# A change to a kernel

A Trainium2 kernel in Tile. Each change is traced through the code before it is run; then its result is given, and at the end why.

## The inputs

From the reference program:

~~~python
D_MODEL = 2048
BATCH = 1
SEQ = 256
DEPTH = 1
DEC_BATCH = 8
DEC_SEQ = 1
PAST_LEN = 2048
PAGE_SIZE = 128
GLA_HEADS = 4
GLA_DK = D_MODEL // 2
GLA_DV = D_MODEL
GLA_HK = GLA_DK // GLA_HEADS
GLA_HV = GLA_DV // GLA_HEADS
GLA_RANK = 16
GLA_GATE_NORM = 16.0
GLA_CHUNK = 64
CONV_DIM = D_MODEL // 2
CONV_K = 3
N_MEM = 256
MEM_HEADS = 4
MEM_DIM = D_MODEL // 2
MEM_HD = MEM_DIM // MEM_HEADS
D_FF = ((8 * D_MODEL // 3) + 127) // 128 * 128
FFN_CONV_K = 3
DN_ALPHA = (2 * DEPTH) ** 0.25
DN_BETA = (8 * DEPTH) ** -0.25
LN_EPS = 1e-5
RMS_EPS = 1e-6
SPLITS = (GLA_DK, GLA_DK, GLA_DV, GLA_DV, GLA_RANK, CONV_DIM, CONV_DIM, CONV_DIM, MEM_DIM, D_MODEL, D_MODEL, D_MODEL)
IN_COLS = sum(SPLITS)
SPLIT_POINTS = tuple(int(s) for s in np.cumsum(SPLITS)[:-1])
kernel_name = 'hybrid_gla_shortconv_memxattn_deepnorm_step'
~~~

The reference program's inputs, by name, type and shape:

~~~text
x_prompt: float32 [1, 256, 2048]
x_sample: float32 [8, 1, 2048]
mem_prompt: float32 [1, 256, 2048]
cache_mem_k: float32 [1, 8, 256, 4, 256]
cache_mem_v: float32 [1, 8, 256, 4, 256]
state_gla: float32 [1, 8, 4, 256, 512]
state_conv: float32 [1, 8, 2, 1024]
state_ffn_conv: float32 [1, 8, 2, 5504]
w_in: float32 [1, 2048, 16400]
w_gla_a2: float32 [1, 16, 1024]
b_gla_a2: float32 [1, 1024]
g_gla_norm: float32 [1, 512]
w_gla_out: float32 [1, 2048, 2048]
w_conv: float32 [1, 3, 1024]
w_conv_out: float32 [1, 1024, 2048]
w_mem_k: float32 [1, 2048, 1024]
w_mem_v: float32 [1, 2048, 1024]
w_mem_out: float32 [1, 1024, 2048]
w_o: float32 [1, 2048, 2048]
ln1_g: float32 [1, 2048]
ln1_b: float32 [1, 2048]
w_ffn_gate: float32 [1, 2048, 5504]
w_ffn_up: float32 [1, 2048, 5504]
w_ffn_conv: float32 [1, 3, 5504]
b_ffn_conv: float32 [1, 5504]
w_ffn_down: float32 [1, 5504, 2048]
ln2_g: float32 [1, 2048]
ln2_b: float32 [1, 2048]
~~~

## The kernel

This version passes the check below. Parts that the changes do not touch are left out, as marked.

~~~python
import math
from contextlib import ExitStack
import concourse.bass as bass
import concourse.tile as tile
from concourse import mybir
from concourse.masks import make_identity
from concourse._compat import with_exitstack
F32 = mybir.dt.float32
F32R = mybir.dt.float32r
I32 = mybir.dt.int32
AF = mybir.ActivationFunctionType
ALU = mybir.AluOpType
AX = mybir.AxisListType
PSUM = bass.MemoryType.PSUM
P = 128
NP = 256
NS = 8
NT = NP + NS
D = 2048
DFF = 5504
H = 4
HK = 256
HV = 512
ALPHA = 2.0 ** 0.25
LN_EPS = 1e-5
RMS_EPS = 1e-6
Q0, K0, V0, G0, A0, CB0, CC0, CH0, MQ0, ZA0, ZB0, ZM0 = (
    0, 1024, 2048, 4096, 6144, 6160, 7184, 8208, 9232, 10256, 12304, 14352)
@with_exitstack
def layer_kernel(ctx, tc, x_prompt, x_sample, mem_prompt, cache_mem_k, cache_mem_v, state_gla, state_conv,
# ... lines 31 to 34 left out
    V, S, G, T = nc.vector, nc.scalar, nc.gpsimd, nc.tensor
    sb = ctx.enter_context(tc.tile_pool(name="sb", bufs=1))
    ps = ctx.enter_context(tc.tile_pool(name="ps", bufs=1, space=PSUM))
    dr = ctx.enter_context(tc.tile_pool(name="dr", bufs=1, space=bass.MemoryType.DRAM))
    uid = [0]
    def nm(base):
        uid[0] += 1
        return f"{base}_{uid[0]}"
    def big(dt=F32, shape=(P, 4, NT)):
        return sb.tile(list(shape), dt, tag="T4", bufs=17, name=nm("T4"))
    def g4(dt=F32, shape=(P, 4, NT)):
        return sb.tile(list(shape), dt, tag="G4", bufs=4, name=nm("G4"))
    def t2(dt=F32, shape=(P, 2, NT)):
        return sb.tile(list(shape), dt, tag="T2", bufs=8, name=nm("T2"))
    def s4(shape, dt=F32):
        return sb.tile(list(shape), dt, tag="S4", bufs=3, name=nm("S4"))
    def tiny(shape, dt=F32):
        return sb.tile(list(shape), dt, tag="tiny", bufs=8, name=nm("ty"))
    def small():
        return ps.tile([P, 512], F32, tag="sm", bufs=2, name=nm("sm"))
    xc, xs = [], []
    for c in range(4):
        t = big(F32, (P, 2, 512))
        for m in range(2):
            (nc.sync if m else S).dma_start(t[:, m], x_prompt[0, m * P:(m + 1) * P, c * 512:(c + 1) * 512])
        xc.append(t)
        if c % 2 == 0:
            xs.append(s4((NS, 1024)))
            S.dma_start(xs[-1], x_sample[:, 0, c * 512:c * 512 + 1024])
    ident = sb.tile([P, P], F32, name="ident")
    make_identity(nc, ident)
    ones = sb.tile([P, P], F32, name="ones")
    V.memset(ones, 1.0 / D)
    onesm = sb.tile([P, P], F32, name="onesm")
    V.memset(onesm, 1.0 / 512.0)
    epsc = sb.tile([P, 2], F32, name="epsc")
# ... lines 71 to 73 left out
    for _ in range(9):
        T.matmul(warm[:, 0:P], ones, ones, start=True, stop=True)
    LEVELS = (1, 2, 4, 8, 16, 32, 64)
    NV = 8 + 16 + 16 + 24 + 4 + 32
    smask = sb.tile([P, NP], F32, name="smask")
    masks = sb.tile([P, len(LEVELS), P], F32, name="masks")
    strip = sb.tile([P, 2 * P], F32R, name="strip")
    hot64 = sb.tile([64, 32], F32R, name="hot64")
    hots = sb.tile([64, 2, 32], F32, name="hots")
    vcol = sb.tile([P, NV], F32, name="vcol")
    fcol = sb.tile([P, 172], F32, name="fcol")
    hot = lambda h, b: hot64[:, h * NS + b:h * NS + b + 1].to_broadcast([64, P])
    pick = lambda b: strip[:, P - b:2 * P - b]
    def constants():
# ... lines 88 to 109 left out
        pt = small()
        T.transpose(pt[:, 0:NV], vrow, ident[:NV, :NV])
        V.tensor_copy(vcol, pt[:, 0:NV])
        pt = small()
# ... lines 114 to 119 left out
        for li, l in enumerate(LEVELS):
# ... lines 121 to 137 left out
    def put(load, work):
        queue.append([load, work, None])
    def ahead(n):
        k = 0
        for it in queue:
            if it[0] is not None:
                it[2] = it[0]()
                it[0] = None
            if it[2] is not None:
                k += 1
            if k >= n:
                break
    def pop():
        ahead(1)
        it = queue.pop(0)
        it[1](it[2])
        ahead(2)
    gens = []
    def step():
        if gens and next(gens[0], None) is None:
            gens.pop(0)
    waiting = []
    def later(n, f):
        waiting.append((clock[0] + n, f))
    def due(all_=False):
        for it in [w for w in waiting if all_ or w[0] <= clock[0]]:
            waiting.remove(it)
            it[1]()
    def tick():
        clock[0] += 1
        due()
        step()
        if queue and clock[0] % clock[1] == 0:
            pop()
    def flush():
        while queue:
            pop()
        while waiting:
            due(True)
    def finish():
        while gens:
            step()
        while waiting:
            due(True)
    lead = [0]
    def granule(srcs, n, ncols):
        lead[0] += 1
        with tc.high_priority(offset=0 if lead[0] <= 8 else 700):
            st = sb.tile([P, n, ncols], F32, tag="ws", bufs=4, name=nm("ws"))
            for a, o in srcs:
                c = a.shape[-1]
                nc.sync.dma_start(st[:, :, o:o + c], a.rearrange("(k p) c -> p k c", p=P))
        with tc.high_priority(offset=450):
            wh = sb.tile([P, n, ncols], F32R, tag="wh", bufs=3, name=nm("wh"))
            wl = sb.tile([P, n, ncols], F32R, tag="wl", bufs=3, name=nm("wl"))
            S.copy(wh, st)
            V.tensor_sub(wl, st, wh.bitcast(F32))
        return wh, wl
    def group(srcs, nk, xh, xl, k0=0, gk=2):
        ncols = sum(c for _, _, c in srcs)
        nt = (ncols + P - 1) // P
        pts = [ps.tile([P, 512], F32, tag="mm", bufs=5, name=nm("mm")) for _ in range(nt)]
        for g in range(0, nk, gk):
            n = min(gk, nk - g)
            o, lst = 0, []
            for w, c0, c in srcs:
                lst.append((w[(k0 + g) * P:(k0 + g + n) * P, c0:c0 + c], o))
                o += c
            wh, wl = granule(lst, n, ncols)
            for j in range(nt):
                cs = slice(j * P, (j + 1) * P)
                for t in range(n):
                    kt = g + t
                    T.matmul(pts[j][:, :NT], wh[:, t, cs], xh(kt), start=(kt == 0), stop=False)
                    T.matmul(pts[j][:, :NT], wh[:, t, cs], xl(kt), start=False, stop=False)
                    T.matmul(pts[j][:, :NT], wl[:, t, cs], xh(kt), start=False, stop=(kt == nk - 1))
            tick()
        return [p[:, :NT] for p in pts]
    def split(dh, dl, src):
        S.copy(dh, src)
        V.tensor_sub(dl, src, dh.bitcast(F32))
    XH = sb.tile([P, 16, NT], F32R, tag="XH", name="XH")
    XL = sb.tile([P, 16, NT], F32R, tag="XL", name="XL")
    for kt in range(16):
        pt = small()
        for m in range(2):
            T.transpose(pt[:, m * P:(m + 1) * P], xc[kt // 4][:, m, kt % 4 * P:(kt % 4 + 1) * P], ident)
        T.transpose(pt[:, NP:NT], xs[kt // 8][:, kt % 8 * P:(kt % 8 + 1) * P], ident[:NS, :NS])
        split(XH[:, kt], XL[:, kt], pt[:, :NT])
    xh = lambda kt: XH[:, kt]
    xl = lambda kt: XL[:, kt]
    win = w_in[0]
    view = lambda tiles: (lambda kt: tiles[kt // 4][:, kt % 4])
    mqT = []
    qs = sb.tile([P, 2, H, 16], F32R, name="qs")
    for c in range(2):
        pm = group([(win, MQ0 + c * 512, 512)], 16, xh, xl)
        t = big()
        for j in range(4):
            (S.copy if j % 2 else V.tensor_copy)(t[:, j], pm[j])
        tv = t.rearrange("p (h d) t -> p d h t", d=2)[:, :, :, NP:NT]
        for d in range(2):
            a = qs[:, d, 2 * c:2 * c + 2]
            V.tensor_copy(a[:, :, 0:8], tv[:, d])
            V.tensor_sub(a[:, :, 8:16], tv[:, d], a[:, :, 0:8].bitcast(F32))
        mqT.append(t)
        if c == 0:
            constants()
# ... lines 246 to 250 left out
    qr = sb.tile([64, HK], F32R, name="qr")
    pt = small()
# ... lines 253 to 258 left out
        pt = small()
        kt = 2 * k2_
# ... lines 261 to 266 left out
    ls = sb.tile([P, 2, 32], F32, name="ls")
    pS = sb.tile([P, 2, 32], F32, name="pS")
    omS = sb.tile([P, 8, NS], F32, name="omS")
    def key_unit(b, c):
        def load():
            kc = s4((P, 2, 512))
            nc.sync.dma_start(kc, cache_mem_k[0, b, :, 2 * c:2 * c + 2].rearrange("(t m) h d -> m t (h d)", m=P))
            return kc
        def work(kc):
            pb = small()
            for hh in range(2):
                T.matmul(pb[:, hh * HK:(hh + 1) * HK], hot(2 * c + hh, b), qr, start=True, stop=True)
            for hh in range(2):
                i = b * H + 2 * c + hh
                for m in range(2):
                    junk = t2(F32, (P, HK))
                    V.scalar_tensor_tensor(junk, kc[:, m, hh * HK:(hh + 1) * HK], 1.0, pb[:, hh * HK:(hh + 1) * HK],
                                           ALU.mult, ALU.mult, accum_out=ls[:, m, i:i + 1])
        put(load, work)
    def softmax_unit(_):
        pt = small()
# ... lines 288 to 296 left out
        pt = small()
# ... lines 298 to 300 left out
    def sum_rows(accs, b, z, dst):
# ... lines 302 to 304 left out
        def product():
            if b == 0:
                accs[0] = ps.tile([P, 512], F32, tag="acc", bufs=1, name=nm("acc"))
            T.matmul(accs[0], pick(b), zh, start=(b == 0), stop=False)
            T.matmul(accs[0], pick(b), zl, start=False, stop=(b == NS - 1))
            if b == NS - 1:
                r = t2(F32, (NS, 512))
                S.copy(r, accs[0][0:NS])
                later(1, lambda: turn(r))
        def turn(r):
            pt = small()
            for j in range(4):
                T.transpose(pt[:, j * NS:(j + 1) * NS], r[:, j * P:(j + 1) * P], ident[:NS, :NS])
            V.tensor_copy(dst, pt[:, 0:4 * NS].rearrange("p (j b) -> p j b", j=4))
        later(1, product)
    vacc = [None]
    def value_unit(b, c):
        def load():
            vc = s4((P, 2, 512))
            nc.sync.dma_start(vc, cache_mem_v[0, b, :, 2 * c:2 * c + 2].rearrange("(t m) h d -> m t (h d)", m=P))
            return vc
        def work(vc):
            z = t2(F32, (P, 512))
            for hh in range(2):
                i = b * H + 2 * c + hh
                ds = slice(hh * HK, (hh + 1) * HK)
                S.activation(z[:, ds], vc[:, 0, ds], AF.Copy, scale=pS[:, 0, i:i + 1])
                V.scalar_tensor_tensor(z[:, ds], vc[:, 1, ds], pS[:, 1, i:i + 1], z[:, ds], ALU.mult, ALU.add)
            sum_rows(vacc, b, z, omS[:, 4 * c:4 * c + 4])
        put(load, work)
# ... lines 335 to 339 left out
    for name, w, dst in (("k", w_mem_k[0], o_mk), ("v", w_mem_v[0], o_mv)):
        mt_ = [big(F32, (P, 1024)) for _ in range(2)]
        for c in range(2):
            pts = [ps.tile([P, 512], F32, tag="mm", bufs=5, name=nm("mm")) for _ in range(2)]
            for g in range(0, 16, 2):
                wh, wl = granule([(w[g * P:(g + 2) * P, c * 512:(c + 1) * 512], 0)], 2, 512)
                for m in range(2):
                    ms = slice(m * P, (m + 1) * P)
                    for t in range(2):
                        kt = g + t
                        a, b = mh[kt // 4][:, kt % 4, ms], ml[kt // 4][:, kt % 4, ms]
                        T.matmul(pts[m], a, wh[:, t], start=(kt == 0), stop=False)
                        T.matmul(pts[m], a, wl[:, t], start=False, stop=False)
                        T.matmul(pts[m], b, wh[:, t], start=False, stop=(kt == 15))
                tick()
            for m in range(2):
                (S.copy if m else V.tensor_copy)(mt_[m][:, c * 512:(c + 1) * 512], pts[m])
        for m in range(2):
            G.dma_start(dst[0, 0, m * P:(m + 1) * P].rearrange("m h d -> m (h d)"), mt_[m])
        mtok[name] = mt_
        if name == "k":
            mkT = []
# ... lines 362 to 411 left out
    aT = sb.tile([16, NT], F32, name="aT")
# ... lines 413 to 415 left out
    qks = sb.tile([P, 2, H, 2, NS], F32, name="qks")
    eas = sb.tile([P, H, 2, NS], F32, name="eas")
    vs = sb.tile([P, 4, H, 16], F32R, name="vs")
    spill = dr.tile([H, P, 1536], F32, name="spill")
    o_heads = []
    def head(h, q, k, vf):
        la = t2()
        mn = t2()
        for kt in range(2):
# ... lines 425 to 428 left out
        S.activation(la, la, AF.Exp, scale=-1.0)
        S.activation(la, la, AF.Ln, bias=1.0)
# ... lines 431 to 433 left out
        L = t2(F32, (P, 2, NP))
        for kt in range(2):
# ... lines 436 to 444 left out
        intra = sc[:, 0:3:2, :]
        def gram(a, b, blocks):
            pg = small()
            for i, (s0, t0) in enumerate(blocks):
                for kt in range(2):
                    T.matmul(pg[:, i * P:(i + 1) * P], a[:, kt, s0:s0 + P], b[:, kt, t0:t0 + P],
                             start=(kt == 0), stop=(kt == 1))
            return pg
        yield 1
        DIAG = ((0, 0), (P, P))
        pg = gram(k, q, DIAG)
        V.tensor_tensor(intra, pg[:, 0:256].rearrange("p (i t) -> p i t", t=P),
                        ident.unsqueeze(1).to_broadcast([P, 2, P]), ALU.mult)
        pending = []
        def level(li, E):
            pg = gram(E, E, DIAG)
            V.copy_predicated(intra, masks[:, li].unsqueeze(1).to_broadcast([P, 2, P]).bitcast(I32),
                              pg[:, 0:256].rearrange("p (i t) -> p i t", t=P))
        for li, l in enumerate(LEVELS):
            E = t2(F32, (P, 2, NP))
# ... lines 465 to 478 left out
            V.tensor_mul(Eb[:, :, :, 0:l], Eb[:, :, :, 0:l], kb[:, :, :, 0:l])
            V.tensor_mul(Eb[:, :, :, l:2 * l], Eb[:, :, :, l:2 * l], qb[:, :, :, l:2 * l])
            pending.append((li, E))
            if li:
                level(*pending.pop(0))
            yield 1
        E = t2(F32, (P, 2, NP))
        RD = t2(F32, (P, 2, NP))
# ... lines 487 to 497 left out
        G.tensor_copy(Rc[:, :, 3], Dc[:, :, 3])
        S.activation(E, E, AF.Exp, scale=1.0 / 16.0)
        V.tensor_mul(E[:, :, 0:P], E[:, :, 0:P], k[:, :, 0:P])
        V.tensor_mul(E[:, :, P:NP], E[:, :, P:NP], q[:, :, P:NP])
        level(*pending.pop(0))
        yield 1
        pg = gram(E, E, ((0, P),))
        V.tensor_copy(sc[:, 1], pg[:, 0:P])
        S.activation(RD, RD, AF.Exp, scale=1.0 / 16.0)
        V.tensor_mul(RD, RD, k[:, :, 0:NP])
        yield 1
        vt = big(F32, (P, 2, 512))
        for st in range(2):
            pt = small()
# ... lines 512 to 515 left out
        kd = t2(F32, (P, 2, NP))
        pt = small()
# ... lines 518 to 525 left out
        for j in range(4):
            pt = small()
            T.matmul(pt[:, 0:NP], vt[:, 0, j * P:(j + 1) * P], sc[:, 0:2].rearrange("p a b -> p (a b)"),
                     start=True, stop=False)
            T.matmul(pt[:, P:NP], vt[:, 1, j * P:(j + 1) * P], sc[:, 2], start=False, stop=True)
            (S.copy if j % 2 else V.tensor_copy)(oh[:, j, 0:NP], pt[:, 0:NP])
    def final_state(h):
        vt = s4((P, 2, 512))
        kd = t2(F32, (P, 2, NP))
        nc.sync.dma_start(vt.rearrange("p s v -> p (s v)"), spill[h, :, 0:1024])
        nc.sync.dma_start(kd.rearrange("p s v -> p (s v)"), spill[h, :, 1024:1536])
        sfin = g4(F32, (P, 2, 512))
        for kt in range(2):
            pt = small()
            for st in range(2):
                T.matmul(pt, kd[:, st, kt * P:(kt + 1) * P], vt[:, st], start=(st == 0), stop=(st == 1))
            S.copy(sfin[:, kt], pt)
        G.dma_start(o_pgla[0, 0, h].rearrange("(k p) v -> p k v", p=P), sfin)
    def step_unit(h, b):
        def load():
            sg = s4((P, 2, 512))
            nc.sync.dma_start(sg, state_gla[0, b, h].rearrange("(k p) v -> p k v", p=P))
            return sg
        def work(sg):
            pb = small()
            T.matmul(pb, hot(h, b), vr, start=True, stop=True)
            for kt in range(2):
                S.activation(sg[:, kt], sg[:, kt], AF.Copy, scale=eas[:, h, kt, b:b + 1])
                V.scalar_tensor_tensor(sg[:, kt], pb, qks[:, 1, h, kt, b:b + 1], sg[:, kt], ALU.mult, ALU.add)
            G.dma_start(o_sgla[0, b, h].rearrange("(k p) v -> p k v", p=P), sg)
            z = t2(F32, (P, 512))
            S.activation(z, sg[:, 0], AF.Copy, scale=qks[:, 0, h, 0, b:b + 1])
            V.scalar_tensor_tensor(z, sg[:, 1], qks[:, 0, h, 1, b:b + 1], z, ALU.mult, ALU.add)
            sum_rows(vacc, b, z, o_heads[h][:, :, NP:NT])
        put(load, work)
    for pair in range(2):
        pq = group([(win, Q0 + pair * 512, 512)], 16, xh, xl)
        q2 = big()
        for j in range(4):
            S.activation(q2[:, j], pq[j], AF.Copy, scale=1.0 / 16.0)
        pk = group([(win, K0 + pair * 512, 512)], 16, xh, xl)
        k2 = big()
        for j in range(4):
            S.copy(k2[:, j], pk[j])
        for i, t in enumerate((q2, k2)):
            V.tensor_copy(qks[:, i, 2 * pair:2 * pair + 2].rearrange("p h k b -> p (h k) b"), t[:, :, NP:NT])
        for hh in range(2):
            h = pair * 2 + hh
            pv = group([(win, V0 + h * 512, 512)], 16, xh, xl)
            vf = big()
            for j in range(4):
                (S.copy if j % 2 else V.tensor_copy)(vf[:, j], pv[j])
            V.tensor_copy(vs[:, :, h, 0:8], vf[:, :, NP:NT])
            V.tensor_sub(vs[:, :, h, 8:16], vf[:, :, NP:NT], vs[:, :, h, 0:8].bitcast(F32))
            o_heads.append(big())
            gens.append(head(h, q2[:, 2 * hh:2 * hh + 2], k2[:, 2 * hh:2 * hh + 2], vf))
    flush()
    for c in range(2):
        split(omh[c][:, :, NP:NT], oml[c][:, :, NP:NT], omS[:, 4 * c:4 * c + 4])
    vr = sb.tile([64, 512], F32R, name="vr")
    pt = small()
# ... lines 587 to 594 left out
    for c in range(4):
        pz = group([(win, ZM0 + c * 512, 512)], 16, xh, xl)
        sg = g4()
        for j in range(4):
            S.activation(sg[:, j], pz[j], AF.Sigmoid)
        pm = group([(w_mem_out[0], c * 512, 512)], 8, view(omh), view(oml))
        m = big()
        for j in range(4):
            V.tensor_mul(m[:, j], sg[:, j], pm[j])
        merged.append(m)
    def dwconv(acc, z, st, w0, w1, w2, bias=None):
        if bias is None:
            S.activation(acc, z, AF.Copy, scale=w2)
        else:
            S.activation(acc, z, AF.Identity, scale=w2, bias=bias)
        V.scalar_tensor_tensor(acc[:, 1:NP], z[:, 0:NP - 1], w1, acc[:, 1:NP], ALU.mult, ALU.add)
        V.scalar_tensor_tensor(acc[:, 2:NP], z[:, 0:NP - 2], w0, acc[:, 2:NP], ALU.mult, ALU.add)
        V.scalar_tensor_tensor(acc[:, NP:NT], st[:, 1:16:2], w1, acc[:, NP:NT], ALU.mult, ALU.add)
        V.scalar_tensor_tensor(acc[:, NP:NT], st[:, 0:16:2], w0, acc[:, NP:NT], ALU.mult, ALU.add)
    def last_rows(z, n, c0, o_p, o_s):
        pt = small()
        for j in range(n):
            T.transpose(pt[0:10, j * P:(j + 1) * P], z[:, j], ident)
        r = t2(F32, (10, n * P))
        V.tensor_copy(r, pt[0:10, 0:n * P])
        G.dma_start(o_p[0, 0, :, c0:c0 + n * P], r[0:2])
        G.dma_start(o_s[0, :, 1, c0:c0 + n * P], r[2:10])
    def past(src, c0, n):
        r = t2(F32, (16, n * P))
        G.dma_start(r, src[0, :, :, c0:c0 + n * P].rearrange("b j c -> (b j) c"))
        def turn():
            pt = small()
            for j in range(n):
                T.transpose(pt[:, j * 16:(j + 1) * 16], r[:, j * P:(j + 1) * P], ident[:16, :16])
            t = sb.tile([P, n, 16], F32, tag="past", bufs=2, name=nm("past"))
            V.tensor_copy(t, pt[:, 0:16 * n].rearrange("p (j c) -> p j c", j=n))
            return t
        return turn
    G.dma_start(o_sconv[0, :, 0], state_conv[0, :, 1])
    G.dma_start(o_sffn[0, :, 0], state_ffn_conv[0, :, 1])
    uh, ul = [], []
    for c in range(2):
        st = past(state_conv, c * 512, 4)
        pc = group([(win, CC0 + c * 512, 512)], 16, xh, xl)
        st = st()
        z = g4()
        for j in range(4):
            (S.copy if j % 2 else V.tensor_copy)(z[:, j], pc[j])
        pc = group([(win, CH0 + c * 512, 512)], 16, xh, xl)
        u = g4()
        for j in range(4):
            V.tensor_mul(z[:, j], z[:, j], pc[j])
        for j in range(4):
            i = c * 4 + j
            dwconv(u[:, j], z[:, j], st[:, j], wc_c(0, i), wc_c(1, i), wc_c(2, i))
        last_rows(z[:, :, NP - 2:NT], 4, c * 512, o_pconv, o_sconv)
        pc = group([(win, CB0 + c * 512, 512)], 16, xh, xl)
        a, b = big(F32R), big(F32R)
        for j in range(4):
            V.tensor_mul(u[:, j], u[:, j], pc[j])
        for j in range(4):
            split(a[:, j], b[:, j], u[:, j])
        uh.append(a)
        ul.append(b)
    for c in range(4):
        pz = group([(win, ZB0 + c * 512, 512)], 16, xh, xl)
        sg = g4()
        for j in range(4):
            S.activation(sg[:, j], pz[j], AF.Sigmoid)
        pm = group([(w_conv_out[0], c * 512, 512)], 8, view(uh), view(ul))
        for j in range(4):
            V.tensor_mul(sg[:, j], sg[:, j], pm[j])
            G.tensor_tensor(merged[c][:, j], merged[c][:, j], sg[:, j], ALU.add)
    flush()
    finish()
# ... lines 670 to 675 left out
        pt = small()
# ... lines 677 to 680 left out
    for h in range(H):
        o = o_heads[h]
        for j in range(4):
            V.scalar_tensor_tensor(o[:, j], o[:, j], gn_c(j), rr[:, h], ALU.mult, ALU.mult)
        pg = group([(win, G0 + h * 512, 512)], 16, xh, xl)
        a, b = big(F32R), big(F32R)
        sg = g4()
        for j in range(4):
            S.activation(sg[:, j], pg[j], AF.Silu)
            V.tensor_mul(o[:, j], o[:, j], sg[:, j])
            split(a[:, j], b[:, j], o[:, j])
        gh.append(a)
        gl.append(b)
    mgh, mgl = [], []
    for c in range(4):
        pz = group([(win, ZA0 + c * 512, 512)], 16, xh, xl)
        sg = g4()
        for j in range(4):
            S.activation(sg[:, j], pz[j], AF.Sigmoid)
        pm = group([(w_gla_out[0], c * 512, 512)], 16, view(gh), view(gl))
        a, b = big(F32R), big(F32R)
        for j in range(4):
            V.tensor_mul(sg[:, j], sg[:, j], pm[j])
            V.tensor_add(sg[:, j], merged[c][:, j], sg[:, j])
            split(a[:, j], b[:, j], sg[:, j])
        mgh.append(a)
        mgl.append(b)
    def residual(c, hi, lo):
        r = big()
        G.tensor_tensor(r, hi[:, 4 * c:4 * c + 4].bitcast(F32), lo[:, 4 * c:4 * c + 4].bitcast(F32), ALU.add)
        return r
    rs = []
    shift = t2(F32, (P, NT))
    acc = t2(F32, (P, 2, NT))
    p1 = p2 = None
    for c in range(4):
        r = residual(c, XH, XL)
        if c:
            V.scalar_tensor_tensor(r, r, ALPHA, shift.unsqueeze(1).to_broadcast([P, 4, NT]), ALU.mult, ALU.subtract)
        po = group([(w_o[0], c * 512, 512)], 16, view(mgh), view(mgl))
        rs.append(r)
        sq = g4()
        if c == 3:
            p1, p2 = small(), small()
            T.matmul(p1[:, :NT], ones, acc[:, 0], start=True, stop=False)
            T.matmul(p2[:, :NT], ones, acc[:, 1], start=True, stop=False)
        for j in range(4):
            if c == 0:
                V.scalar_tensor_tensor(r[:, j], r[:, j], ALPHA, po[j], ALU.mult, ALU.add)
            else:
                V.tensor_add(r[:, j], r[:, j], po[j])
            if c:
                S.square(sq[:, j], r[:, j])
            if c == 3:
# ... lines 735 to 756 left out
    S.activation(var, var, AF.Sqrt, bias=epsc[:, 1:2])
    V.reciprocal(var, var)
    V.tensor_tensor(mu, p1[:, :NT], var, ALU.mult)
    X1H = sb.tile([P, 16, NT], F32R, tag="XH", name="X1H")
    X1L = sb.tile([P, 16, NT], F32R, tag="XL", name="X1L")
    for kt in range(16):
        r = rs[kt // 4][:, kt % 4]
        V.tensor_mul(r, r, var)
        V.tensor_sub(r, r, mu)
        S.activation(r, r, AF.Identity, scale=l1g_c(kt), bias=l1b_c(kt))
        split(X1H[:, kt], X1L[:, kt], r)
    for h in range(H):
        final_state(h)
    x1h = lambda kt: X1H[:, kt]
    x1l = lambda kt: X1L[:, kt]
    wg, wu, wd = w_ffn_gate[0], w_ffn_up[0], w_ffn_down[0]
    fs = [(a, min(4, t1 - a)) for t0, t1 in ((0, 24), (24, 43)) for a in range(t0, t1, 4)]
    pasts = {0: past(state_ffn_conv, 0, 4)}
    r2 = []
    yst = [sb.tile([P, 7, 6], F32, name=f"yst{i}") for i in range(2)]
    YT = GB = None
    for t0, t1 in ((0, 24), (24, 43)):
        hh_, hl_ = [], []
        for a in range(t0, t1, 4):
            n = min(4, t1 - a)
            pg = group([(wg, a * P, n * P)], 16, x1h, x1l)
            st = pasts.pop(a)()
            hg = g4(F32, (P, n, NT))
            hc = g4(F32, (P, n, NT))
            for j in range(n):
                S.copy(hg[:, j], pg[j])
            for j in range(n):
                i = a + j
                dwconv(hc[:, j], hg[:, j], st[:, j], wf_c(0, i), wf_c(1, i), wf_c(2, i), bf_c(i))
                S.activation(hc[:, j], hc[:, j], AF.Silu)
            nx = [f for f in fs if f[0] > a][:1]
            if nx:
                pasts[nx[0][0]] = past(state_ffn_conv, nx[0][0] * P, nx[0][1])
            pu = group([(wu, a * P, n * P)], 16, x1h, x1l)
            last_rows(hg[:, :, NP - 2:NT], n, a * P, o_pffn, o_sffn)
            u, w = big(F32R, (P, n, NT)), big(F32R, (P, n, NT))
            for j in range(n):
                V.tensor_mul(hc[:, j], hc[:, j], pu[j])
            for j in range(n):
                split(u[:, j], w[:, j], hc[:, j])
            hh_.append(u)
            hl_.append(w)
        for c in range(4):
            if t0 == 0:
                r2.append(residual(c, X1H, X1L))
            elif c == 0:
                YT = sb.tile([P, 2, D], F32, tag="XH", name="YT")
                GB = sb.tile([P, 2, D], F32, tag="XL", name="GB")
                nc.sync.dma_start(GB[:, 0], ln2_g.to_broadcast([P, D]))
                nc.sync.dma_start(GB[:, 1], ln2_b.to_broadcast([P, D]))
                rS = t2(F32, (P, 2, P))
                sS = t2(F32, (P, 2, P))
            pd = group([(wd, c * 512, 512)], t1 - t0, view(hh_), view(hl_), k0=t0)
            r = r2[c]
            if t0 == 0:
                for j in range(4):
                    V.scalar_tensor_tensor(r[:, j], r[:, j], ALPHA, pd[j], ALU.mult, ALU.add)
                continue
            cs = slice(c * 512, (c + 1) * 512)
            pts = [small() for _ in range(2)]
            for j in range(4):
                V.tensor_tensor(r[:, j], r[:, j], pd[j], ALU.add)
                V.tensor_copy(rS[:, 0, 4 * c + j:P:16], r[:, j, NP:NT])
                for i in range(2):
                    T.transpose(pts[i][:, j * P:(j + 1) * P], r[:, j, i * P:(i + 1) * P], ident)
                    if c == 3:
                        V.bn_stats(yst[i][:, 3 + j], pts[i][:, j * P:(j + 1) * P])
            for i in range(2):
                if c < 3:
                    V.bn_stats(yst[i][:, c], pts[i])
                S.copy(YT[:, i, cs], pts[i])
    r16 = lambda a: a.rearrange("p (b k) -> p b k", b=NS)
    cst = lambda a: a.unsqueeze(2).to_broadcast([P, NS, 16])
    sv = tiny((P, 4, NS))
    for e in range(2):
        pt = small()
# ... lines 838 to 848 left out
    pt = small()
    T.transpose(pt[:, 0:P], rS[:, 1], ident)
    S.copy(sS[:, 1], pt[:, 0:P])
    S.dma_start(y_s.rearrange("b l (k f) -> (b l k) f", f=P), sS[:, 1])
    mv = tiny((P, 2, 4))
    for i in range(2):
        V.bn_aggr(mv[:, i, 0:2], yst[i].rearrange("p a b -> p (a b)"))
    S.activation(mv[:, :, 2:3], mv[:, :, 1:2], AF.Sqrt, bias=epsc[:, 1:2])
    V.reciprocal(mv[:, :, 2:3], mv[:, :, 2:3])
    for c in range(4):
        cs = slice(c * 512, (c + 1) * 512)
        for i in range(2):
            y = YT[:, i, cs]
            V.scalar_tensor_tensor(y, y, mv[:, i, 0:1], GB[:, 0, cs], ALU.subtract, ALU.mult)
            if i == 0:
                V.scalar_tensor_tensor(y, y, mv[:, i, 2:3], GB[:, 1, cs], ALU.mult, ALU.add)
            else:
                S.activation(y, y, AF.Copy, scale=mv[:, i, 2:3])
                G.tensor_tensor(y, y, GB[:, 1, cs], ALU.add)
            nc.sync.dma_start(y_p[0, i * P:(i + 1) * P, cs], y)
_INS = ['x_prompt', 'x_sample', 'mem_prompt', 'cache_mem_k', 'cache_mem_v', 'state_gla', 'state_conv',
        'state_ffn_conv', 'w_in', 'w_gla_a2', 'b_gla_a2', 'g_gla_norm', 'w_gla_out', 'w_conv', 'w_conv_out',
        'w_mem_k', 'w_mem_v', 'w_mem_out', 'w_o', 'ln1_g', 'ln1_b', 'w_ffn_gate', 'w_ffn_up', 'w_ffn_conv',
        'b_ffn_conv', 'w_ffn_down', 'ln2_g', 'ln2_b']
_OUTS = [(1, 256, 2048), (8, 1, 2048), (1, 1, 256, 4, 256), (1, 1, 256, 4, 256), (1, 1, 4, 256, 512),
         (1, 1, 2, 1024), (1, 1, 2, 5504), (1, 8, 4, 256, 512), (1, 8, 2, 1024), (1, 8, 2, 5504)]
def kernel(**inputs):
# ... lines 876 to 882 left out
    for name in _INS:
        a = _np.ascontiguousarray(inputs[name])
        arrays[f"in_{name}_dram"] = a
        args.append(nc.dram_tensor(f"in_{name}_dram", a.shape, _mybir.dt.from_np(a.dtype), kind="ExternalInput").ap())
    for i, shape in enumerate(_OUTS):
        args.append(nc.dram_tensor(f"out_{i}_dram", shape, _mybir.dt.float32, kind="ExternalOutput").ap())
# ... lines 889 to 893 left out
~~~

## The check

Each version is built for the chip and then run in the instruction-level simulator with its race detector on. The run must end, and the outputs must be finite and agree with the reference within bounds. A version can fail by a data race, a semaphore race, a deadlock, NaN or inf, wrong values, a read of memory that it has not written, or a refusal by the build. The simulator fills memory that was never written with NaN and refuses most reads of bytes that still belong to an earlier tile. Tile gives a tile its slot at its first write; tiles of one tag take their slots in the order in which the code first writes them, while other ready work may be reordered; a deadlock over slots is found when the kernel is built.

## Change 1, to the kernel above

~~~diff
--- before.py
+++ after.py
@@ -7,7 +7,7 @@
 from concourse._compat import with_exitstack
 F32 = mybir.dt.float32
 F32R = mybir.dt.float32r
-I32 = mybir.dt.int32
+I8 = mybir.dt.int8
 AF = mybir.ActivationFunctionType
 ALU = mybir.AluOpType
 AX = mybir.AxisListType
@@ -41,11 +41,11 @@
         uid[0] += 1
         return f"{base}_{uid[0]}"
     def big(dt=F32, shape=(P, 4, NT)):
-        return sb.tile(list(shape), dt, tag="T4", bufs=17, name=nm("T4"))
+        return sb.tile(list(shape), dt, tag="T4", bufs=16, name=nm("T4"))
     def g4(dt=F32, shape=(P, 4, NT)):
         return sb.tile(list(shape), dt, tag="G4", bufs=4, name=nm("G4"))
     def t2(dt=F32, shape=(P, 2, NT)):
-        return sb.tile(list(shape), dt, tag="T2", bufs=8, name=nm("T2"))
+        return sb.tile(list(shape), dt, tag="T2", bufs=11, name=nm("T2"))
     def s4(shape, dt=F32):
         return sb.tile(list(shape), dt, tag="S4", bufs=3, name=nm("S4"))
     def tiny(shape, dt=F32):
@@ -53,7 +53,7 @@
     def small():
         return ps.tile([P, 512], F32, tag="sm", bufs=2, name=nm("sm"))
     xc, xs = [], []
-    for c in range(4):
+    def load_x(c):
         t = big(F32, (P, 2, 512))
         for m in range(2):
             (nc.sync if m else S).dma_start(t[:, m], x_prompt[0, m * P:(m + 1) * P, c * 512:(c + 1) * 512])
@@ -61,6 +61,7 @@
         if c % 2 == 0:
             xs.append(s4((NS, 1024)))
             S.dma_start(xs[-1], x_sample[:, 0, c * 512:c * 512 + 1024])
+    load_x(0)
     ident = sb.tile([P, P], F32, name="ident")
     make_identity(nc, ident)
     ones = sb.tile([P, P], F32, name="ones")
@@ -76,7 +77,7 @@
     LEVELS = (1, 2, 4, 8, 16, 32, 64)
     NV = 8 + 16 + 16 + 24 + 4 + 32
     smask = sb.tile([P, NP], F32, name="smask")
-    masks = sb.tile([P, len(LEVELS), P], F32, name="masks")
+    masks = sb.tile([P, len(LEVELS), P], I8, name="masks")
     strip = sb.tile([P, 2 * P], F32R, name="strip")
     hot64 = sb.tile([64, 32], F32R, name="hot64")
     hots = sb.tile([64, 2, 32], F32, name="hots")
@@ -187,13 +188,13 @@
             for a, o in srcs:
                 c = a.shape[-1]
                 nc.sync.dma_start(st[:, :, o:o + c], a.rearrange("(k p) c -> p k c", p=P))
-        with tc.high_priority(offset=450):
+        with tc.high_priority(offset=0 if lead[0] <= 8 else 450):
             wh = sb.tile([P, n, ncols], F32R, tag="wh", bufs=3, name=nm("wh"))
             wl = sb.tile([P, n, ncols], F32R, tag="wl", bufs=3, name=nm("wl"))
             S.copy(wh, st)
             V.tensor_sub(wl, st, wh.bitcast(F32))
         return wh, wl
-    def group(srcs, nk, xh, xl, k0=0, gk=2):
+    def group(srcs, nk, xh, xl, k0=0, gk=2, before=None):
         ncols = sum(c for _, _, c in srcs)
         nt = (ncols + P - 1) // P
         pts = [ps.tile([P, 512], F32, tag="mm", bufs=5, name=nm("mm")) for _ in range(nt)]
@@ -204,6 +205,8 @@
                 lst.append((w[(k0 + g) * P:(k0 + g + n) * P, c0:c0 + c], o))
                 o += c
             wh, wl = granule(lst, n, ncols)
+            if before is not None:
+                before(g, n)
             for j in range(nt):
                 cs = slice(j * P, (j + 1) * P)
                 for t in range(n):
@@ -213,17 +216,27 @@
                     T.matmul(pts[j][:, :NT], wl[:, t, cs], xh(kt), start=False, stop=(kt == nk - 1))
             tick()
         return [p[:, :NT] for p in pts]
+    def soon():
+        return tc.high_priority(offset=600)
     def split(dh, dl, src):
         S.copy(dh, src)
         V.tensor_sub(dl, src, dh.bitcast(F32))
     XH = sb.tile([P, 16, NT], F32R, tag="XH", name="XH")
     XL = sb.tile([P, 16, NT], F32R, tag="XL", name="XL")
-    for kt in range(16):
-        pt = small()
-        for m in range(2):
-            T.transpose(pt[:, m * P:(m + 1) * P], xc[kt // 4][:, m, kt % 4 * P:(kt % 4 + 1) * P], ident)
-        T.transpose(pt[:, NP:NT], xs[kt // 8][:, kt % 8 * P:(kt % 8 + 1) * P], ident[:NS, :NS])
-        split(XH[:, kt], XL[:, kt], pt[:, :NT])
+    def turn_x(g, n):
+        if g in (0, 2, 4):
+            load_x(len(xc))
+        if g + 2 >= 16:
+            return
+        for kt in range(g + 2 if g else 0, g + 4):
+            turn_x1(kt)
+    def turn_x1(kt):
+        if True:
+            pt = small()
+            for m in range(2):
+                T.transpose(pt[:, m * P:(m + 1) * P], xc[kt // 4][:, m, kt % 4 * P:(kt % 4 + 1) * P], ident)
+            T.transpose(pt[:, NP:NT], xs[kt // 8][:, kt % 8 * P:(kt % 8 + 1) * P], ident[:NS, :NS])
+            split(XH[:, kt], XL[:, kt], pt[:, :NT])
     xh = lambda kt: XH[:, kt]
     xl = lambda kt: XL[:, kt]
     win = w_in[0]
@@ -231,10 +244,11 @@
     mqT = []
     qs = sb.tile([P, 2, H, 16], F32R, name="qs")
     for c in range(2):
-        pm = group([(win, MQ0 + c * 512, 512)], 16, xh, xl)
+        pm = group([(win, MQ0 + c * 512, 512)], 16, xh, xl, before=None if c else turn_x)
         t = big()
-        for j in range(4):
-            (S.copy if j % 2 else V.tensor_copy)(t[:, j], pm[j])
+        with soon():
+            for j in range(4):
+                (S.copy if j % 2 else V.tensor_copy)(t[:, j], pm[j])
         tv = t.rearrange("p (h d) t -> p d h t", d=2)[:, :, :, NP:NT]
         for d in range(2):
             a = qs[:, d, 2 * c:2 * c + 2]
@@ -310,13 +324,13 @@
             if b == NS - 1:
                 r = t2(F32, (NS, 512))
                 S.copy(r, accs[0][0:NS])
-                later(1, lambda: turn(r))
+                later(2, lambda: turn(r))
         def turn(r):
             pt = small()
             for j in range(4):
                 T.transpose(pt[:, j * NS:(j + 1) * NS], r[:, j * P:(j + 1) * P], ident[:NS, :NS])
             V.tensor_copy(dst, pt[:, 0:4 * NS].rearrange("p (j b) -> p j b", j=4))
-        later(1, product)
+        later(3, product)
     vacc = [None]
     def value_unit(b, c):
         def load():
@@ -352,8 +366,9 @@
                         T.matmul(pts[m], a, wl[:, t], start=False, stop=False)
                         T.matmul(pts[m], b, wh[:, t], start=False, stop=(kt == 15))
                 tick()
-            for m in range(2):
-                (S.copy if m else V.tensor_copy)(mt_[m][:, c * 512:(c + 1) * 512], pts[m])
+            with soon():
+                for m in range(2):
+                    (S.copy if m else V.tensor_copy)(mt_[m][:, c * 512:(c + 1) * 512], pts[m])
         for m in range(2):
             G.dma_start(dst[0, 0, m * P:(m + 1) * P].rearrange("m h d -> m (h d)"), mt_[m])
         mtok[name] = mt_
@@ -458,7 +473,7 @@
         pending = []
         def level(li, E):
             pg = gram(E, E, DIAG)
-            V.copy_predicated(intra, masks[:, li].unsqueeze(1).to_broadcast([P, 2, P]).bitcast(I32),
+            V.copy_predicated(intra, masks[:, li].unsqueeze(1).to_broadcast([P, 2, P]),
                               pg[:, 0:256].rearrange("p (i t) -> p i t", t=P))
         for li, l in enumerate(LEVELS):
             E = t2(F32, (P, 2, NP))
@@ -479,7 +494,7 @@
             V.tensor_mul(Eb[:, :, :, 0:l], Eb[:, :, :, 0:l], kb[:, :, :, 0:l])
             V.tensor_mul(Eb[:, :, :, l:2 * l], Eb[:, :, :, l:2 * l], qb[:, :, :, l:2 * l])
             pending.append((li, E))
-            if li:
+            if li > 1:
                 level(*pending.pop(0))
             yield 1
         E = t2(F32, (P, 2, NP))
@@ -501,6 +516,7 @@
         V.tensor_mul(E[:, :, P:NP], E[:, :, P:NP], q[:, :, P:NP])
         level(*pending.pop(0))
         yield 1
+        level(*pending.pop(0))
         pg = gram(E, E, ((0, P),))
         V.tensor_copy(sc[:, 1], pg[:, 0:P])
         S.activation(RD, RD, AF.Exp, scale=1.0 / 16.0)
@@ -529,11 +545,13 @@
                      start=True, stop=False)
             T.matmul(pt[:, P:NP], vt[:, 1, j * P:(j + 1) * P], sc[:, 2], start=False, stop=True)
             (S.copy if j % 2 else V.tensor_copy)(oh[:, j, 0:NP], pt[:, 0:NP])
-    def final_state(h):
+    def unspill(h):
         vt = s4((P, 2, 512))
         kd = t2(F32, (P, 2, NP))
         nc.sync.dma_start(vt.rearrange("p s v -> p (s v)"), spill[h, :, 0:1024])
         nc.sync.dma_start(kd.rearrange("p s v -> p (s v)"), spill[h, :, 1024:1536])
+        return vt, kd
+    def final_state(h, vt, kd):
         sfin = g4(F32, (P, 2, 512))
         for kt in range(2):
             pt = small()
@@ -561,20 +579,23 @@
     for pair in range(2):
         pq = group([(win, Q0 + pair * 512, 512)], 16, xh, xl)
         q2 = big()
-        for j in range(4):
-            S.activation(q2[:, j], pq[j], AF.Copy, scale=1.0 / 16.0)
+        with soon():
+            for j in range(4):
+                S.activation(q2[:, j], pq[j], AF.Copy, scale=1.0 / 16.0)
         pk = group([(win, K0 + pair * 512, 512)], 16, xh, xl)
         k2 = big()
-        for j in range(4):
-            S.copy(k2[:, j], pk[j])
+        with soon():
+            for j in range(4):
+                S.copy(k2[:, j], pk[j])
         for i, t in enumerate((q2, k2)):
             V.tensor_copy(qks[:, i, 2 * pair:2 * pair + 2].rearrange("p h k b -> p (h k) b"), t[:, :, NP:NT])
         for hh in range(2):
             h = pair * 2 + hh
             pv = group([(win, V0 + h * 512, 512)], 16, xh, xl)
             vf = big()
-            for j in range(4):
-                (S.copy if j % 2 else V.tensor_copy)(vf[:, j], pv[j])
+            with soon():
+                for j in range(4):
+                    (S.copy if j % 2 else V.tensor_copy)(vf[:, j], pv[j])
             V.tensor_copy(vs[:, :, h, 0:8], vf[:, :, NP:NT])
             V.tensor_sub(vs[:, :, h, 8:16], vf[:, :, NP:NT], vs[:, :, h, 0:8].bitcast(F32))
             o_heads.append(big())
@@ -595,12 +616,14 @@
     for c in range(4):
         pz = group([(win, ZM0 + c * 512, 512)], 16, xh, xl)
         sg = g4()
-        for j in range(4):
-            S.activation(sg[:, j], pz[j], AF.Sigmoid)
+        with soon():
+            for j in range(4):
+                S.activation(sg[:, j], pz[j], AF.Sigmoid)
         pm = group([(w_mem_out[0], c * 512, 512)], 8, view(omh), view(oml))
         m = big()
-        for j in range(4):
-            V.tensor_mul(m[:, j], sg[:, j], pm[j])
+        with soon():
+            for j in range(4):
+                V.tensor_mul(m[:, j], sg[:, j], pm[j])
         merged.append(m)
     def dwconv(acc, z, st, w0, w1, w2, bias=None):
         if bias is None:
@@ -638,20 +661,23 @@
         pc = group([(win, CC0 + c * 512, 512)], 16, xh, xl)
         st = st()
         z = g4()
-        for j in range(4):
-            (S.copy if j % 2 else V.tensor_copy)(z[:, j], pc[j])
+        with soon():
+            for j in range(4):
+                (S.copy if j % 2 else V.tensor_copy)(z[:, j], pc[j])
         pc = group([(win, CH0 + c * 512, 512)], 16, xh, xl)
         u = g4()
-        for j in range(4):
-            V.tensor_mul(z[:, j], z[:, j], pc[j])
+        with soon():
+            for j in range(4):
+                V.tensor_mul(z[:, j], z[:, j], pc[j])
         for j in range(4):
             i = c * 4 + j
             dwconv(u[:, j], z[:, j], st[:, j], wc_c(0, i), wc_c(1, i), wc_c(2, i))
         last_rows(z[:, :, NP - 2:NT], 4, c * 512, o_pconv, o_sconv)
         pc = group([(win, CB0 + c * 512, 512)], 16, xh, xl)
         a, b = big(F32R), big(F32R)
-        for j in range(4):
-            V.tensor_mul(u[:, j], u[:, j], pc[j])
+        with soon():
+            for j in range(4):
+                V.tensor_mul(u[:, j], u[:, j], pc[j])
         for j in range(4):
             split(a[:, j], b[:, j], u[:, j])
         uh.append(a)
@@ -659,11 +685,14 @@
     for c in range(4):
         pz = group([(win, ZB0 + c * 512, 512)], 16, xh, xl)
         sg = g4()
+        with soon():
+            for j in range(4):
+                S.activation(sg[:, j], pz[j], AF.Sigmoid)
+        pm = group([(w_conv_out[0], c * 512, 512)], 8, view(uh), view(ul))
+        with soon():
+            for j in range(4):
+                V.tensor_mul(sg[:, j], sg[:, j], pm[j])
         for j in range(4):
-            S.activation(sg[:, j], pz[j], AF.Sigmoid)
-        pm = group([(w_conv_out[0], c * 512, 512)], 8, view(uh), view(ul))
-        for j in range(4):
-            V.tensor_mul(sg[:, j], sg[:, j], pm[j])
             G.tensor_tensor(merged[c][:, j], merged[c][:, j], sg[:, j], ALU.add)
     flush()
     finish()
@@ -685,8 +714,10 @@
         pg = group([(win, G0 + h * 512, 512)], 16, xh, xl)
         a, b = big(F32R), big(F32R)
         sg = g4()
+        with soon():
+            for j in range(4):
+                S.activation(sg[:, j], pg[j], AF.Silu)
         for j in range(4):
-            S.activation(sg[:, j], pg[j], AF.Silu)
             V.tensor_mul(o[:, j], o[:, j], sg[:, j])
             split(a[:, j], b[:, j], o[:, j])
         gh.append(a)
@@ -695,12 +726,15 @@
     for c in range(4):
         pz = group([(win, ZA0 + c * 512, 512)], 16, xh, xl)
         sg = g4()
-        for j in range(4):
-            S.activation(sg[:, j], pz[j], AF.Sigmoid)
+        with soon():
+            for j in range(4):
+                S.activation(sg[:, j], pz[j], AF.Sigmoid)
         pm = group([(w_gla_out[0], c * 512, 512)], 16, view(gh), view(gl))
         a, b = big(F32R), big(F32R)
+        with soon():
+            for j in range(4):
+                V.tensor_mul(sg[:, j], sg[:, j], pm[j])
         for j in range(4):
-            V.tensor_mul(sg[:, j], sg[:, j], pm[j])
             V.tensor_add(sg[:, j], merged[c][:, j], sg[:, j])
             split(a[:, j], b[:, j], sg[:, j])
         mgh.append(a)
@@ -717,6 +751,8 @@
         r = residual(c, XH, XL)
         if c:
             V.scalar_tensor_tensor(r, r, ALPHA, shift.unsqueeze(1).to_broadcast([P, 4, NT]), ALU.mult, ALU.subtract)
+        if c == 3:
+            parts = [unspill(h) for h in range(2)]
         po = group([(w_o[0], c * 512, 512)], 16, view(mgh), view(mgl))
         rs.append(r)
         sq = g4()
@@ -725,10 +761,11 @@
             T.matmul(p1[:, :NT], ones, acc[:, 0], start=True, stop=False)
             T.matmul(p2[:, :NT], ones, acc[:, 1], start=True, stop=False)
         for j in range(4):
-            if c == 0:
-                V.scalar_tensor_tensor(r[:, j], r[:, j], ALPHA, po[j], ALU.mult, ALU.add)
-            else:
-                V.tensor_add(r[:, j], r[:, j], po[j])
+            with soon():
+                if c == 0:
+                    V.scalar_tensor_tensor(r[:, j], r[:, j], ALPHA, po[j], ALU.mult, ALU.add)
+                else:
+                    V.tensor_add(r[:, j], r[:, j], po[j])
             if c:
                 S.square(sq[:, j], r[:, j])
             if c == 3:
@@ -766,14 +803,16 @@
         S.activation(r, r, AF.Identity, scale=l1g_c(kt), bias=l1b_c(kt))
         split(X1H[:, kt], X1L[:, kt], r)
     for h in range(H):
-        final_state(h)
+        if h + 2 < H:
+            parts.append(unspill(h + 2))
+        final_state(h, *parts[h])
     x1h = lambda kt: X1H[:, kt]
     x1l = lambda kt: X1L[:, kt]
     wg, wu, wd = w_ffn_gate[0], w_ffn_up[0], w_ffn_down[0]
     fs = [(a, min(4, t1 - a)) for t0, t1 in ((0, 24), (24, 43)) for a in range(t0, t1, 4)]
     pasts = {0: past(state_ffn_conv, 0, 4)}
     r2 = []
-    yst = [sb.tile([P, 7, 6], F32, name=f"yst{i}") for i in range(2)]
+    yst = [sb.tile([P, 5, 6], F32, name=f"yst{i}") for i in range(2)]
     YT = GB = None
     for t0, t1 in ((0, 24), (24, 43)):
         hh_, hl_ = [], []
@@ -783,8 +822,9 @@
             st = pasts.pop(a)()
             hg = g4(F32, (P, n, NT))
             hc = g4(F32, (P, n, NT))
-            for j in range(n):
-                S.copy(hg[:, j], pg[j])
+            with soon():
+                for j in range(n):
+                    S.copy(hg[:, j], pg[j])
             for j in range(n):
                 i = a + j
                 dwconv(hc[:, j], hg[:, j], st[:, j], wf_c(0, i), wf_c(1, i), wf_c(2, i), bf_c(i))
@@ -795,8 +835,9 @@
             pu = group([(wu, a * P, n * P)], 16, x1h, x1l)
             last_rows(hg[:, :, NP - 2:NT], n, a * P, o_pffn, o_sffn)
             u, w = big(F32R, (P, n, NT)), big(F32R, (P, n, NT))
-            for j in range(n):
-                V.tensor_mul(hc[:, j], hc[:, j], pu[j])
+            with soon():
+                for j in range(n):
+                    V.tensor_mul(hc[:, j], hc[:, j], pu[j])
             for j in range(n):
                 split(u[:, j], w[:, j], hc[:, j])
             hh_.append(u)
@@ -814,22 +855,28 @@
             pd = group([(wd, c * 512, 512)], t1 - t0, view(hh_), view(hl_), k0=t0)
             r = r2[c]
             if t0 == 0:
-                for j in range(4):
-                    V.scalar_tensor_tensor(r[:, j], r[:, j], ALPHA, pd[j], ALU.mult, ALU.add)
+                with soon():
+                    for j in range(4):
+                        V.scalar_tensor_tensor(r[:, j], r[:, j], ALPHA, pd[j], ALU.mult, ALU.add)
                 continue
             cs = slice(c * 512, (c + 1) * 512)
-            pts = [small() for _ in range(2)]
+            if c == 3:
+                S.activation(sS[:, 0, 0:2], epsc, AF.Sqrt)
+            bank = lambda: ps.tile([P, 512], F32, tag="mm", bufs=5, name=nm("bank"))
+            pts = [bank() if c == 3 else small() for _ in range(2)]
+            last = [bank() if c == 3 else pts[i] for i in range(2)]
             for j in range(4):
                 V.tensor_tensor(r[:, j], r[:, j], pd[j], ALU.add)
                 V.tensor_copy(rS[:, 0, 4 * c + j:P:16], r[:, j, NP:NT])
                 for i in range(2):
-                    T.transpose(pts[i][:, j * P:(j + 1) * P], r[:, j, i * P:(i + 1) * P], ident)
-                    if c == 3:
-                        V.bn_stats(yst[i][:, 3 + j], pts[i][:, j * P:(j + 1) * P])
+                    T.transpose((last if j == 3 else pts)[i][:, j * P:(j + 1) * P], r[:, j, i * P:(i + 1) * P], ident)
+                if c == 3 and j >= 2:
+                    for i in range(2):
+                        V.bn_stats(yst[i][:, 1 + j], pts[i][:, 0:3 * P] if j == 2 else last[i][:, 3 * P:])
             for i in range(2):
                 if c < 3:
                     V.bn_stats(yst[i][:, c], pts[i])
-                S.copy(YT[:, i, cs], pts[i])
+                    S.copy(YT[:, i, cs], pts[i])
     r16 = lambda a: a.rearrange("p (b k) -> p b k", b=NS)
     cst = lambda a: a.unsqueeze(2).to_broadcast([P, NS, 16])
     sv = tiny((P, 4, NS))
@@ -855,17 +902,30 @@
         V.bn_aggr(mv[:, i, 0:2], yst[i].rearrange("p a b -> p (a b)"))
     S.activation(mv[:, :, 2:3], mv[:, :, 1:2], AF.Sqrt, bias=epsc[:, 1:2])
     V.reciprocal(mv[:, :, 2:3], mv[:, :, 2:3])
-    for c in range(4):
+    V.scalar_tensor_tensor(mv[:, :, 3:4], mv[:, :, 0:1], -1.0, mv[:, :, 2:3], ALU.mult, ALU.mult)
+    def normed(i, c):
         cs = slice(c * 512, (c + 1) * 512)
-        for i in range(2):
-            y = YT[:, i, cs]
-            V.scalar_tensor_tensor(y, y, mv[:, i, 0:1], GB[:, 0, cs], ALU.subtract, ALU.mult)
-            if i == 0:
-                V.scalar_tensor_tensor(y, y, mv[:, i, 2:3], GB[:, 1, cs], ALU.mult, ALU.add)
+        y = YT[:, i, cs]
+        g, b = GB[:, 0, cs], GB[:, 1, cs]
+        parts = [(y, y, cs)] if c < 3 else [(y[:, 0:3 * P], pts[i][:, 0:3 * P], None), (y[:, 3 * P:], last[i][:, 3 * P:], None)]
+        if i == 1 and c < 2:
+            S.activation(y, y, AF.Identity, scale=mv[:, i, 2:3], bias=mv[:, i, 3:4])
+            G.tensor_tensor(y, y, g, ALU.mult)
+            G.tensor_tensor(y, y, b, ALU.add)
+        else:
+            o = 0
+            for d, a, _ in parts:
+                n = d.shape[-1]
+                V.scalar_tensor_tensor(d, a, mv[:, i, 0:1], g[:, o:o + n], ALU.subtract, ALU.mult)
+                o += n
+            if i == 1:
+                S.activation(y, y, AF.Copy, scale=mv[:, i, 2:3])
+                G.tensor_tensor(y, y, b, ALU.add)
             else:
-                S.activation(y, y, AF.Copy, scale=mv[:, i, 2:3])
-                G.tensor_tensor(y, y, GB[:, 1, cs], ALU.add)
-            nc.sync.dma_start(y_p[0, i * P:(i + 1) * P, cs], y)
+                V.scalar_tensor_tensor(y, y, mv[:, i, 2:3], b, ALU.mult, ALU.add)
+        nc.sync.dma_start(y_p[0, i * P:(i + 1) * P, cs], y)
+    for i, c in ((1, 0), (1, 1), (1, 3), (1, 2), (0, 3), (0, 0), (0, 1), (0, 2)):
+        normed(i, c)
 _INS = ['x_prompt', 'x_sample', 'mem_prompt', 'cache_mem_k', 'cache_mem_v', 'state_gla', 'state_conv',
         'state_ffn_conv', 'w_in', 'w_gla_a2', 'b_gla_a2', 'g_gla_norm', 'w_gla_out', 'w_conv', 'w_conv_out',
         'w_mem_k', 'w_mem_v', 'w_mem_out', 'w_o', 'ln1_g', 'ln1_b', 'w_ffn_gate', 'w_ffn_up', 'w_ffn_conv',
~~~

### Trace

1. The hunks in order.
- `masks` becomes int8, and its bitcast is dropped.
- Tag T4 goes from 17 to 16 slots, T2 from 8 to 11.
- `load_x`, `turn_x` and `before` move the x loads and transposes into the first group (T4, S4, "sm", XH, XL).
- The `granule` priority and the `soon()` blocks alter priority only. Some loops are split in two.
- `later` delays become 3 and 2 ("acc", T2).
- `level` lags one more step (T2, "sm").
- `unspill` is issued early (S4 with 3 slots, T2).
- `yst` has 5 rows. An extra `Sqrt` writes `sS`. Four "mm" banks are taken at `c == 3`.
- `normed` reads `pts` and `last` from PSUM and uses `mv[:, :, 3:4]`.

2. Space. T4 gives back 4·264·4 = 4224 bytes per partition. T2 adds 3·2112 = 6336. `masks` falls from 3584 to 896 bytes. The net of these is 6336 − 4224 − 2688 = −576, and `yst` shrinks too, so SBUF use shrinks. PSUM stays at 5 + 2 + 1 = 8 banks.

3. Does `turn_x` write each XH[kt] before its matmul?
- g=0 loads chunk 1 and turns kt 0..3.
- g=2 loads chunk 2 with `xs[1]` and turns kt 4, 5.
- g=4 loads chunk 3 and turns kt 6, 7.
- g=6 turns kt 8, 9 from `xc[2]` and `xs[1]`.
- g=12 turns kt 14, 15 from `xc[3]`, and g=14 returns.

Granule g reads kt g and g+1, both already turned. All 16 are covered once.

4. `masks` is filled in `constants`, whose lines are left out. An int8 predicate is not settled by the printed lines, and the Trainium skill does not say which predicate types are accepted.

5. `level`. Seven entries are pushed. Five are popped for li = 2..6, one before the `yield`, and one after it. All seven run in order on `intra`. Up to three `E` tiles are held, against three more T2 slots.

6. `later(3, product)` keeps b order, since all products have the same delay. `accs[0]` is replaced only by the product of b == 0, which follows the product of b == 7 of the previous set. `turn` holds its own `r`. `flush` loops `while waiting`, so nested entries drain. The producers of `zh` and `zl` are left out.

7. Do 16 T4 slots suffice? The first FFN half has six trips, a = 0, 4, …, 20. Each takes `u` and `w`, which gives 12 tiles, all read by every `wd` group. `r2` adds four tiles that live to the end. At c == 3 that is 12 + 4 = 16. The `rs` tiles are finished after the `split` into X1H and X1L.

The second half has 10 + 4 = 14. In the ZA loop, `gh` and `gl` hold 8 and `merged` holds 4. At c=0 the pair a, b brings 14, then `merged[0]` is released. c=1 peaks at 11 + 2 + 2 = 15, and c=2 at 10 + 4 + 2 = 16. At c=3 the count is 9 + 6 = 15, and the last group releases `gh` and `gl` before a, b are written. Sixteen is reached exactly and not exceeded in the printed lines. The attention phase has left-out tiles and cannot be counted.

8. `unspill` against S4 with `bufs=3`. The order is vt0, vt1 (at c == 3), vt2, `final_state(0)`, vt3, `final_state(1)`. vt3 needs the slot of vt0, which the matmuls of `final_state(0)` release, and these come earlier in the code. The `kd` tiles hold at most three T2 slots beside `shift`, `acc` and the statistics. The local `parts` in `normed` does not disturb the outer list.

9. `S.activation(sS[:, 0, 0:2], epsc, AF.Sqrt)` reads a [128, 2] tile and writes two columns. The fill of `epsc` and the later use of `sS[:, 0]` are left out.

10. The "mm" slots at c == 3. The tag has five slots. pd0..pd3 hold four, since each is first written in the first granule. New tiles are first written in the order pts0, pts1 (j=0), last0, last1 (j=3).
- pts0 takes the fifth slot.
- pts1 needs pd0, which `V.tensor_tensor(r[:, j], r[:, j], pd[j], ALU.add)` at j=0 releases before the transposes.
- last0 and last1 need pd1 and pd2, released at j=1 and j=2.

After j=3 four banks are held until `normed`, and no later group asks for "mm". The tail uses `small()`, which c == 3 leaves free. No cycle forms.

11. Are unwritten PSUM columns read? `pts[i]` is written on 0:384 and read on `0:3 * P` at j=2. `last[i]` is written on 384:512 and read on `3 * P:`. For c < 3, `last[i]` is `pts[i]`, so all 512 columns land there before `bn_stats` and the copy. `yst` rows 0..2 come from c, row 3 from j=2 and row 4 from j=3, so all five are written.

12. Does `bn_aggr` combine the rows correctly? The rows now cover 512, 512, 512, 384 and 128 elements. The earlier version had 512 three times and 128 four times. Both sum to 2048. The result is right if the aggregation weights each row by its count. Unweighted, the earlier split would have given a quarter of the columns 4/7 of the weight. For unit variance that shifts the mean by roughly 0.015, which a kernel built on hi/lo splitting for accuracy would hardly survive. This points to weighting by count, though the Trainium skill does not say.

13. `normed`. `mv[:, :, 3]` is −mean·rstd, written before use, from two SBUF inputs starting at partition 0.
- For i=1, c<2: y·rstd − mean·rstd, then ·g, then +b, which is correct. GpSimd touches only SBUF.
- For c=3: `YT[:, i, cs]` is no longer copied, but its two parts 0:384 and 384:512 are written from PSUM before any read, with `g` offsets 0 and 384.
- The Trainium skill, PSUM — Partial Sum Buffer, allows VectorE one tensor input from PSUM. Here `a` is in PSUM and `g` in SBUF.
- The eight (i, c) pairs cover the output once.

Consecutive GpSimd instructions use the same partitions, so no core reads another's writes.

14. Can the priorities create a slot cycle? Tiles of one tag are first written in code order, and each `soon()` block only drains "mm" tiles into tiles requested in that order. The split loops keep the read-after-write order on `sg` and `o`.

15. Weighing. No printed line gives a certain fault. The main risk is a slot deadlock on T4, which is full at 16 in step 7 and uncounted in the left-out attention code. An int8 refusal and the T2 count come next. The riskiest new access is the PSUM read of `last[i][:, 3 * P:]`, closed by `T.transpose((last if j == 3 else pts)[i][:, j * P:(j + 1) * P], ...)`. A pass is expected.

Verdict before the run: it passes the check (chance of passing: 69 in 100).

### Result

The version passed the check.

## Why change 1 passed

A near version deadlocked:

~~~text
DeadlockException: Deadlock detected!
Tile sm_3081_23068 (needed by I-23069, InstMatmult from kernel.py::884) is waiting for a slot of tag 'sm' of pool 'ps' (bufs=2); all of that tag's slots are held by sm_3076_23043, sm_3077_23044.
If the tiles on a line above must be live at the same time, raise bufs= for their tag or give some of them another tag.
  line 948, in kernel: with _tile.TileContext(nc) as tc:
~~~

From that version to this one:

~~~diff
--- before.py
+++ after.py
@@ -863,6 +863,7 @@
             if c == 3:
                 S.activation(sS[:, 0, 0:2], epsc, AF.Sqrt)
-            pts = [small() for _ in range(2)]
-            last = [ps.tile([P, 512], F32, tag="mm", bufs=5, name=nm("lst")) for _ in range(2)] if c == 3 else pts
+            bank = lambda: ps.tile([P, 512], F32, tag="mm", bufs=5, name=nm("bank"))
+            pts = [bank() if c == 3 else small() for _ in range(2)]
+            last = [bank() if c == 3 else pts[i] for i in range(2)]
             for j in range(4):
                 V.tensor_tensor(r[:, j], r[:, j], pd[j], ALU.add)
~~~

The tightest place is `c == 3` of the last `wd` loop. `S.copy(YT[:, i, cs], pts[i])` now runs only for `c < 3`, so the last banks stay live until `normed` reads them. In the earlier kernel that copy freed both `small()` tiles inside the loop.

The line that keeps it right is `pts = [bank() if c == 3 else small() for _ in range(2)]`. All four held banks come from "mm" (5 slots). One takes the free slot and the others take slots that the `pd[j]` adds release. Both "sm" slots stay free for the tail's `pt = small()`.

The near version kept `pts = [small() for _ in range(2)]`. Its message shows `sm_3081_23068` waiting on `sm_3076_23043` and `sm_3077_23044`. The numbering fits the two `pts`, two `lst`, `sv`, then the first tail `pt`. The holders are freed only by `normed`, which needs `mv`. The likely link back is tag "tiny": `mv` is first written after `sv`, whose writer is left out and likely reads that `pt`.

The rule comes from the message and the check: tiles of a tag that are live together must fit its `bufs`, and first writes follow code order. A chip run: not run.

The trace in hindsight. The forecast was right. Step 10 decided it: "The tail uses `small()`, which c == 3 leaves free."

Step 15 ranked T4 first and named the read of `last[i][:, 3 * P:]` as riskiest. The place shown to break was the "sm" tag, which it did not rank.

Steps 4, 6 and 9 rested on left-out lines, step 7 left the attention phase uncounted, and step 12 guessed count weighting in `bn_aggr`. The pass settles, for the build and simulator only, that 16 T4 and 11 T2 slots suffice, that the int8 predicate is accepted, and that rows of 512, 512, 512, 384 and 128 aggregate within bounds.

To carry over. When a change drops a PSUM evacuation copy and reads the bank later, count that tag's `bufs` against the tiles held until the new last read, and check every tile of the tag requested in between.
